# A change to a kernel

A Trainium2 kernel in raw Bass. Each change is traced through the code before it is run; then its result is given, and at the end why.

## The inputs

From the reference program:

~~~python
D_MODEL = 2048
BATCH = 1
SEQ = 256
DEPTH = 2
DEC_BATCH = 8
DEC_SEQ = 8
PAST_LEN = 2048
PAGE_SIZE = 128
N_EVEN = (DEPTH + 1) // 2
N_ODD = DEPTH // 2
EPS = 1e-6
CONV_W = 4
W_LRU = D_MODEL // 2
LRU_BLOCKS = 16
LRU_BS = W_LRU // LRU_BLOCKS
LRU_C = 8.0
H_GLA = 4
DK_GLA = D_MODEL // (4 * H_GLA)
DV_GLA = D_MODEL // (2 * H_GLA)
GLA_RANK = 16
GLA_TAU = 16.0
GLA_CHUNK = 64
_HK = H_GLA * DK_GLA
_HV = H_GLA * DV_GLA
SPLIT0 = (W_LRU, 2 * W_LRU, 2 * W_LRU + _HK, 2 * W_LRU + 2 * _HK, 2 * W_LRU + 2 * _HK + _HV, 2 * W_LRU + 2 * _HK + 2 * _HV)
IN0_COLS = 2 * W_LRU + 2 * _HK + 2 * _HV + GLA_RANK
MIX0 = W_LRU + _HV
M_PROJ = 2
D_INNER = M_PROJ * D_MODEL
H_M = 4
DH_M = D_INNER // H_M
QKV_BS = 4
M_CHUNK = 64
N_GROUPS = 4
E_PER_GROUP = 4
N_EXPERTS = N_GROUPS * E_PER_GROUP
TOP_K_FINE = 2
D_EXPERT = 256
kernel_name = 'hawk_gla_mlstm_hmoe_step'
~~~

The reference program's inputs, by name, type and shape:

~~~text
x_prompt: float32 [1, 256, 2048]
x_sample: float32 [8, 8, 2048]
state_lru_conv: float32 [1, 8, 3, 1024]
state_lru_h: float32 [1, 8, 1024]
state_gla_S: float32 [1, 8, 4, 128, 256]
state_mlstm_conv: float32 [1, 8, 3, 4096]
state_mlstm_C: float32 [1, 8, 4, 1024, 1024]
state_mlstm_n: float32 [1, 8, 4, 1024]
state_mlstm_m: float32 [1, 8, 4]
norm_mix_g: float32 [2, 2048]
norm_ffn_g: float32 [2, 2048]
norm_final_g: float32 [2048]
l0_w_in: float32 [1, 2048, 5136]
l0_lru_conv_w: float32 [1, 4, 1024]
l0_lru_conv_b: float32 [1, 1024]
l0_lru_wa: float32 [1, 16, 64, 64]
l0_lru_ba: float32 [1, 1024]
l0_lru_wx: float32 [1, 16, 64, 64]
l0_lru_bx: float32 [1, 1024]
l0_lru_lam: float32 [1, 1024]
l0_gla_wa2: float32 [1, 16, 512]
l0_gla_ba2: float32 [1, 512]
l0_gla_norm_g: float32 [1, 1024]
l0_w_out: float32 [1, 2048, 2048]
l1_w_up: float32 [1, 2048, 8192]
l1_conv_w: float32 [1, 4, 4096]
l1_conv_b: float32 [1, 4096]
l1_wq: float32 [1, 1024, 4, 4]
l1_wk: float32 [1, 1024, 4, 4]
l1_wv: float32 [1, 1024, 4, 4]
l1_w_ig: float32 [1, 12288, 4]
l1_b_ig: float32 [1, 4]
l1_w_fg: float32 [1, 12288, 4]
l1_b_fg: float32 [1, 4]
l1_skip: float32 [1, 4096]
l1_norm_g: float32 [1, 4096]
l1_w_down: float32 [1, 4096, 2048]
moe_w_rg: float32 [2, 2048, 4]
moe_b_rg: float32 [2, 4]
moe_w_re: float32 [2, 2048, 16]
moe_b_re: float32 [2, 16]
moe_w_gate: float32 [2, 16, 2048, 256]
moe_w_up: float32 [2, 16, 2048, 256]
moe_w_down: float32 [2, 16, 256, 2048]
~~~

## The kernel

This version passes the check below. Parts that the changes do not touch are left out, as marked.

~~~python
from contextlib import ExitStack, contextmanager
import concourse.bass as bass
from concourse import mybir
ALU = mybir.AluOpType
ACT = mybir.ActivationFunctionType
AX_X = mybir.AxisListType.X
F32 = mybir.dt.float32
BF16 = mybir.dt.bfloat16
I32 = mybir.dt.int32
P = 128
D = 2048
T_P = 256
B = 8
T_S = 8
T = T_P + B * T_S
TILES = [(0, 128), (128, 128), (256, 64)]
EPS = 1e-6
CW = 4
DC = D // P
W_LRU = 1024
LC = W_LRU // P
# ... lines 22 to 29 left out
IC = DI // P
DH = DI // H
HC = DH // P
NE, NG, EG = 16, 4, 4
FE = 256
CONV0 = (IN0C + 1) * T
GC = 32
# ... lines 37 to 39 left out
KPS = 4
TPB = 4
SPL = 3
ROWS72 = SPL * SPL * T_S
CAP = 64
OVER = 10
# ... lines 46 to 49 left out
PARAM_TILES = [
# ... lines 51 to 65 left out
    def __init__(self, nc, count=150):
# ... lines 67 to 75 left out
                def _(pool):
                    pool.sem_clear(range(min(numbers), max(numbers) + 1))
# ... lines 78 to 82 left out
def signal(m, name):
    yield m.signals.take()
    m.signals.held -= 1
class Mem:
    def __init__(self, nc, ctx):
        self.signals = Signals(nc)
        def sb(name, shape, dt=F32):
            return ctx.enter_context(nc.sbuf_tensor(name, shape, dt))
        self.x = sb("x_resid", [P, DC, T])
        self.xn = sb("x_norm", [P, DC * T])
        self.ring = sb("ring", [P, NSLOT * SLOT])
        self.arena = sb("arena", [P, 21600])
        self.ident = sb("ident", [P, P])
        self.identb = sb("identb", [P, P], BF16)
        self.ones = sb("ones", [P, P])
        self.causal = sb("causal", [P, P])
        self.causal32 = sb("causal32", [P, P])
        self.causal8 = sb("causal8", [64, 64])
        self.prm = sb("params", [P, len(PARAM_TILES) * P])
        self.decay = sb("decay", [P, 2 * LC])
        self.keep32 = sb("keep32", [P, T])
        self.small = sb("small", [P, 1088])
        self.rows = sb("gate_rows", [4, 7 * T])
        self.spare = sb("spare", [P, 2560])
        self.route = sb("route", [P, 2 * NE + OVER + CAP + 2 * PAIRS + 1 + 3])
# ... lines 108 to 113 left out
        self.psum = ctx.enter_context(nc.psum_tensor("psum", [P, 8, 512], F32))
        self.XN = self.xn[:, :].rearrange("p (c t) -> p c t", t=T)
def view(buf, at, *shape):
    n = 1
    for s in shape:
        n *= s
    v = buf[:, at:at + n]
    if len(shape) == 1:
        return v
    names = "abcd"[:len(shape)]
# ... lines 124 to 212 stand in the diff
        self.sq = view(m.arena, 20480, 2, T)
        self.rstd = view(m.arena, 20480 + 2 * T, T)
        self.squared, self.summed, self.root, self.normed = (
            ctx.enter_context(signal(m, name)) for name in ("squared", "summed", "root", "normed"))
    def scalar(self, act):
        for c in range(DC):
            if c >= 2:
                act.wait_ge(self.summed, c - 1)
            act.activation(self.sq[:, c % 2, :], self.m.x[:, c, :], ACT.Square).then_inc(self.squared, 1)
        act.wait_ge(self.root, 1)
        act.activation(self.rstd, self.rstd, ACT.Sqrt).then_inc(self.root, 1)
    def tensor(self, pe):
        for c in range(DC):
            pe.wait_ge(self.squared, c + 1)
            pe.matmul(self.m.psum[:, 7, 0:T], self.m.ones[:, :], self.sq[:, c % 2, :], start=(c == 0),
                      stop=(c == DC - 1)).then_inc(self.summed, 1)
    def vector(self, dve):
        dve.wait_ge(self.summed, DC)
        dve.tensor_scalar(self.rstd, self.m.psum[:, 7, 0:T], 1.0 / D, EPS, ALU.mult, ALU.add).then_inc(self.root, 1)
        dve.wait_ge(self.root, 2)
        dve.reciprocal(self.rstd, self.rstd)
        dve.drain()
        for c in range(DC):
            dve.scalar_tensor_tensor(self.out[:, c, :], self.m.x[:, c, :], param(self.m, self.gain, self.at + c),
                                     self.rstd, ALU.mult, ALU.mult).then_inc(self.normed, 1)
def linear(nc, m, weights, kc, rhs, copy_to=None, conv=None, norm=None, stored=None):
# ... lines 239 to 245 left out
    with ExitStack() as ctx:
# ... lines 247 to 253 left out
        norm = Norm(m, ctx, *norm, m.XN) if norm else None
        block = ctx.enter_context(nc.Block())
# ... lines 256 to 317 left out
        def _(dve):
            if norm:
                norm.vector(dve)
            if copy_to is not None:
                def convolve_pass(i, groups):
                    for cb in range(groups):
                        dve.wait_ge(by_act[cb], i * TPB + 2 * TPB)
                        conv.convolve(dve, (i * cbs + cb) * TPB, TPB).then_inc(by_dve[cb], 1)
# ... lines 326 to 338 left out
                        x = m.x[:, bass.ds(n, 1), :].squeeze(1)
                        dve.tensor_tensor(x, x, ps, ALU.add).then_inc(by_dve[cb], 1)
class Conv:
    def __init__(self, m, xin, xout, chunks, w_name, b_name, passes, silu, leave=0):
# ... lines 343 to 380 stand in the diff
            for k in range(count):
                c = first + k
                x, y = (v[:, bass.ds(c, 1), :].squeeze(1) for v in (self.xin, self.xout))
                w = self.m.prm[:, bass.ds(c + (self.w + j * self.chunks), 1)]
                if d == 0:
                    dve.tensor_scalar(y[:, 0:T_P], x[:, 0:T_P], w, self.m.prm[:, bass.ds(c + self.b, 1)], ALU.mult,
# ... lines 387 to 390 left out
                last = dve.scalar_tensor_tensor(ys[:, :, d:T_S], xs[:, :, 0:T_S - d], w, ys[:, :, d:T_S], ALU.mult,
# ... lines 392 to 398 left out
        def _(dve):
            for i in range(1 + B):
                end = T_P + i * T_S
                dve.tensor_copy(cols[:, i * 3 * chunks:(i + 1) * 3 * chunks].rearrange("p (r c) -> p c r", r=3),
                                xin[:, :, end - 3:end])
# ... lines 404 to 406 left out
def moe(nc, m, I, layer):
    xn = m.XN
# ... lines 409 to 411 left out
    tmp = [view(m.small, 96 + 16 * i, 3, 4) for i in range(10)]
# ... lines 413 to 418 left out
    spare, upto, moved = (view(m.small, 592 + 16 * i, NE) for i in range(3))
# ... lines 420 to 437 left out
    x_tok = view(m.arena, 8192, 3, D)
# ... lines 439 to 442 left out
    x_in = [view(m.xn, 2048, D), view(m.arena, 16384, D)]
# ... lines 444 to 455 left out
    with ExitStack() as ctx:
# ... lines 457 to 460 left out
        before = {"x_landed": [layer * 16 * (PAIRS - PAIRS // 2), layer * 16 * (PAIRS // 2)],
                  "y_stored": layer * PAIRS * 16, "y_landed": layer * 32}
# ... lines 463 to 469 left out
        norm = Norm(m, ctx, "norm_ffn_g", layer * DC, xn)
        block = ctx.enter_context(nc.Block())
# ... lines 472 to 616 left out
        def _(pe):
# ... lines 618 to 658 left out
            for j, (t0, n) in enumerate(TILES):
                for g in range(4):
# ... lines 661 to 666 left out
                    for c in range(4):
                        at = (4 * g + c) * P
# ... lines 669 to 673 left out
        def _(act):
# ... lines 675 to 677 left out
            for i in range(12):
# ... lines 679 to 681 left out
                rows = x_tok[0:n, j, :].rearrange("t (c q k) -> t q k c", c=DC, q=DC)[:, 4 * g:4 * g + 4]
# ... lines 683 to 869 left out
def store_columns(nc, m, columns, n, dram_rows):
    stage = view(m.xn, 0, 8, P)
    tiles = [(i, min(P, n - i)) for i in range(0, n, P)]
    with signal(m, "turned") as turned, signal(m, "copied") as copied, signal(m, "stored") as stored, \
            nc.Block() as block:
        @block.tensor
        def _(pe):
            for i, (a, k) in enumerate(tiles):
                pe.transpose(m.psum[0:k, i, 0:P], columns[:, a:a + k], m.ident[:, :]).then_inc(turned, 1)
        @block.scalar
        def _(act):
            for i, (a, k) in enumerate(tiles):
                act.wait_ge(turned, i + 1)
                act.copy(stage[0:k, i, :], m.psum[0:k, i, 0:P]).then_inc(copied, 1)
        @block.sync
        def _(sp):
            stores = 0
            for i, (a, k) in enumerate(tiles):
                sp.wait_ge(copied, i + 1)
                for lo, hi, rows in dram_rows:
                    f, t = max(lo, a), min(hi, a + k)
                    if f < t:
                        sp.dma_start(rows[f - lo:t - lo, :], stage[f - a:t - a, i, :]).then_inc(stored, 16)
                        stores += 1
            sp.wait_ge(stored, 16 * stores)
def first_projection(nc, m, I, O):
# ... lines 896 to 902 stand in the diff
    wa = view(m.arena, 15700, LC, P)
    wx = view(m.arena, 16800, LC, P)
    wt = view(m.arena, 18200, DC, RANK)
    r, g, a = (view(m.ring, 2560 * i, LC, T) for i in range(3))
    b, h = view(m.spare, 0, LC, T), xc
    ga = proj[:, GA:GA + LC]
    c8 = m.decay[:, 0:LC]
    tl = m.decay[:, LC:2 * LC]
    lam = m.prm[:, PCOL["l0_lru_lam"]:PCOL["l0_lru_lam"] + LC]
    h0 = m.prm[:, PCOL["state_lru_h"]:PCOL["state_lru_h"] + B * LC].rearrange("p (b c) -> p c b", b=B)
# ... lines 913 to 917 left out
    ab = view(m.spare, 0, H, T)
# ... lines 919 to 921 left out
    row_tiles = [(cols, 0, P), (cols, P, 27 * LC - P), (hl, 0, 9 * LC)]
    p_conv, s_conv = (O[n].rearrange("a b r (c p) -> (a b r c) p", p=P) for n in ("p_lru_conv", "s_lru_conv"))
    p_h, s_h = (O[n].rearrange("a b (c p) -> (a b c) p", p=P) for n in ("p_lru_h", "s_lru_h"))
    def cut(v, w):
# ... lines 926 to 944 stand in the diff
        @block.sync
# ... lines 946 to 953 stand in the diff
            for w, name in ((wa, "l0_lru_wa"), (wx, "l0_lru_wx")):
                src = I[name].rearrange("a (c two) i o -> two i (a c) o", two=2)
                sp.dma_start(w[0:64, :, 0:64], src[0]).then_inc(gates_in, 16)
                sp.dma_start(w[64:128, :, 64:128], src[1]).then_inc(gates_in, 16)
# ... lines 958 to 965 left out
            for q in range(B):
                sp.dma_start(ss[:, q, :, :], I["state_gla_S"][0, q].rearrange("h d e -> d h e")).then_inc(states_in, 16)
            sp.wait_ge(rows_kept, 3)
            n = 3 * LC
            sp.dma_start(p_conv, stage[0:n, 0, :]).then_inc(rows_stored, 16)
            sp.dma_start(s_conv[0:P - n, :], stage[n:P, 0, :]).then_inc(rows_stored, 16)
            sp.dma_start(s_conv[P - n:, :], stage[0:27 * LC - P, 1, :]).then_inc(rows_stored, 16)
            sp.dma_start(p_h, stage[0:LC, 2, :]).then_inc(rows_stored, 16)
            sp.dma_start(s_h, stage[LC:9 * LC, 2, :]).then_inc(rows_stored, 16)
            sp.wait_ge(rows_stored, 5 * 16)
            sp.wait_ge(states_in, 16 * B)
        @block.tensor
        def _(pe):
            def group(i):
                for s in range(SLOTS):
# ... lines 981 to 987 stand in the diff
                            mm = pe.matmul(m.psum[:, t, 0:T], slots[:, s, k, t * P:(t + 1) * P], m.XN[:, KPS * s + k, :],
                                           start=(s == 0 and k == 0), stop=(s == SLOTS - 1 and k == KPS - 1))
                            if s == SLOTS - 1 and k == KPS - 1:
                                mm.then_inc(w_done, 1)
                    if s < SLOTS - 1:
                        mm.then_inc(used[s], 1)
# ... lines 994 to 1001 stand in the diff
                mm = pe.matmul(m.psum[0:RANK, 4, 0:T], wt[:, k, :], m.XN[:, k, :], start=(k == 0), stop=(k == DC - 1))
            mm.then_inc(tail_done, 1)
            group(2)
            pe.wait_ge(gates_in, 64)
# ... lines 1006 to 1020 left out
            pe.wait_ge(w2_in, 16)
# ... lines 1022 to 1024 left out
            mm.then_inc(z_done, 1)
            group(7)
            group(8)
            pe.wait_ge(cols_made, 2)
            pe.wait_ge(z_made, 1)
            for i, (src, at, k) in enumerate(row_tiles):
                mm = pe.transpose(m.psum[0:k, 4, i * P:(i + 1) * P], src[:, at:at + k], m.ident[:, :])
            mm.then_inc(rows_turned, 1)
            group(9)
        @block.scalar
        def _(act):
            def keep(i):
                for t in range(TPB):
                    act.wait_ge(w_done, TPB * i + t + 1)
                    act.copy(proj[:, TPB * i + t, :], m.psum[:, t, 0:T]).then_inc(w_kept, 1)
            def sigmoid(q, dst, chunks):
                for c in chunks:
# ... lines 1042 to 1052 stand in the diff
            act.copy(proj[0:RANK, AL, :], m.psum[0:RANK, 4, 0:T]).then_inc(tail_kept, 1)
            keep(2)
            sigmoid(0, r, range(0, 4))
            keep(3)
# ... lines 1057 to 1068 left out
            act.activation(b, b, ACT.Sqrt, scale=-1.0).then_inc(om, 1)
            act.activation(ga, ga, ACT.Gelu_apprx_tanh).then_inc(ge, 1)
            keep(6)
            keep(7)
            act.wait_ge(z_made, 1)
            act.activation(ab, ab, ACT.Exp, scale=-1.0)
            act.drain()
            act.activation(ab, ab, ACT.Ln, bias=1.0).then_inc(lnd, 1)
            act.wait_ge(dd, 1)
            act.activation(qe, t1, ACT.Exp)
            act.activation(ke, t1, ACT.Exp, scale=-1.0)
            act.activation(qi, bc, ACT.Exp).then_inc(ee, 1)
            act.wait_ge(dd, 2)
            act.activation(kh, t1, ACT.Exp)
            act.activation(ebl, ebl, ACT.Exp).then_inc(ee, 1)
            keep(8)
            act.wait_ge(rows_turned, 1)
            for i, (_, _, k) in enumerate(row_tiles):
                act.copy(stage[0:k, i, :], m.psum[0:k, 4, i * P:(i + 1) * P]).then_inc(rows_kept, 1)
# ... lines 1088 to 1096 stand in the diff
            dve.tensor_tensor(c8, c8, tl, ALU.add)
            dve.drain()
            dve.tensor_scalar(c8, c8, -8.0, None, ALU.mult)
            for i in range(2):
                dve.wait_ge(w_kept, TPB * (i + 1))
                conv.convolve(dve, TPB * i, TPB).then_inc(convolved, 1)
            xa = proj[:, XA:XA + LC]
            for i in range(1 + B):
                end = T_P + i * T_S
                dve.tensor_copy(cols[:, i * 3 * LC:(i + 1) * 3 * LC].rearrange("p (r c) -> p c r", r=3),
                                xa[:, :, end - 3:end])
            dve.drain().then_inc(cols_made, 1)
            dve.wait_ge(expd, 2 + 2 * LC)
            dve.drain().then_inc(sig, 1)
            dve.tensor_tensor(g, g, xc, ALU.mult)
            dve.wait_ge(pwr, LC)
# ... lines 1113 to 1115 left out
            dve.wait_ge(pwr, 2 * LC)
# ... lines 1117 to 1167 left out
def gla(nc, m, I, O, stored):
# ... lines 1169 to 1181 left out
    rstd = view(m.small, 592, 10)
    def state(h, c):
# ... lines 1184 to 1191 left out
    with ExitStack() as ctx:
        (v_turned, v_kept, k_turned, k_kept, scored, masked, blocks_made, queries_made, keys_made, upd, taken, o_done, squared, reduced, var,
         root, inverted, intra, scaled_act, scaled_dve, turned, gated) = (ctx.enter_context(signal(m, n)) for n in names)
        block = ctx.enter_context(nc.Block())
        @block.sync
        def _(sp):
            for b in range(B):
                sp.wait_ge(taken, 8 * b + 8)
                sp.dma_start(O["s_gla_S"][0, b].rearrange("h d e -> d h e"), ss[:, b, :, :]).then_inc(stored, 16)
            sp.dma_start(O["p_gla_S"][0, 0].rearrange("h d e -> d h e"), sp_).then_inc(stored, 16)
# ... lines 1202 to 1274 left out
        def _(act):
            gg = proj[:, GG:GG + 8]
            act.activation(gg, gg, ACT.Silu)
            for j, (t0, n) in enumerate(TILES):
                bank = (5, 0, 2)[j]
# ... lines 1280 to 1301 left out
        def _(dve):
# ... lines 1303 to 1308 left out
            for h in range(H):
                dve.wait_ge(scored, h + 1)
                for j, (t0, n) in enumerate(TILES):
                    mask = m.causal8 if j == 2 else m.causal32
                    last = dve.tensor_tensor(att[0:n, h, j, 0:n], m.psum[0:n, h, j * P:j * P + n], mask[0:n, 0:n], ALU.mult)
                last.then_inc(masked, 1)
            for b in range(B):
                t0 = T_P + T_S * b
                last = dve.tensor_copy(qm[:, :, b, T_S * (b % 4):T_S * (b % 4 + 1)], qi[:, :, t0:t0 + T_S])
# ... lines 1318 to 1363 left out
def final_norm(nc, m, O):
    y = view(m.arena, 0, DC, T)
    y_tok = view(m.arena, DC * T, 3, D)
    with ExitStack() as ctx:
        norm = Norm(m, ctx, "norm_final_g", 0, y)
        turned, copied, stored = (ctx.enter_context(signal(m, n)) for n in ("turned", "copied", "stored"))
        block = ctx.enter_context(nc.Block())
        @block.tensor
        def _(pe):
            norm.tensor(pe)
            q = 0
            for j, (t0, n) in enumerate(TILES):
                for g in range(4):
                    pe.wait_ge(norm.normed, 4 * g + 4)
                    if q >= 8:
                        pe.wait_ge(copied, q - 7)
                    for c in range(4):
                        mm = pe.transpose(m.psum[0:n, q % 8, c * P:(c + 1) * P], y[:, 4 * g + c, t0:t0 + n], m.ident[:, :])
                    mm.then_inc(turned, 1)
                    q += 1
        @block.scalar
        def _(act):
            norm.scalar(act)
            q = 0
            for j, (t0, n) in enumerate(TILES):
                for g in range(4):
                    act.wait_ge(turned, q + 1)
                    act.copy(y_tok[0:n, j, g * 512:(g + 1) * 512], m.psum[0:n, q % 8, :]).then_inc(copied, 1)
                    q += 1
        @block.vector
        def _(dve):
            norm.vector(dve)
        @block.sync
        def _(sp):
            outs = [O["y_prompt"][0, 0:P, :], O["y_prompt"][0, P:T_P, :], O["y_sample"].rearrange("b t d -> (b t) d")]
            for j, (t0, n) in enumerate(TILES):
                sp.wait_ge(copied, 4 * (j + 1))
                sp.dma_start(outs[j], y_tok[0:n, j, :]).then_inc(stored, 16)
            sp.wait_ge(stored, 48)
class HeadNorm:
# ... lines 1404 to 1409 left out
        self.summed, self.centred, self.sqd, self.root = summed, centred, sqd, root
# ... lines 1411 to 1413 left out
    def sum(self, pe):
        for c in range(HC):
            mm = pe.matmul(self.m.psum[:, 6, 0:T], self.m.ones[:, :], self.x[:, c, :], start=(c == 0),
                           stop=(c == HC - 1))
        mm.then_inc(self.summed, 1)
# ... lines 1419 to 1456 left out
def gates_and_z(nc, m, I, O, conv, xm, xc, wq, wk, wv, blk, bg, bgf, u_col, m0, wc_row, ml, wcol, n0):
    NW = 3 * IC
# ... lines 1459 to 1481 left out
    with ExitStack() as ctx:
# ... lines 1483 to 1493 left out
        block = ctx.enter_context(nc.Block())
        @block.sync
        def _(sp):
# ... lines 1497 to 1508 left out
            src = I["state_mlstm_n"].rearrange("a b h (c p) -> (a b h c) p", p=P)
# ... lines 1510 to 1549 left out
        def _(pe):
# ... lines 1551 to 1597 left out
            for i, (a, k) in enumerate(row_tiles):
                bank = 7 if i < 4 else 4
# ... lines 1600 to 1617 left out
        def _(act):
# ... lines 1619 to 1648 left out
            for i, (a, k) in enumerate(row_tiles):
                bank = 7 if i < 4 else 4
# ... lines 1651 to 1662 left out
        def _(dve):
# ... lines 1664 to 1677 left out
            for o in range(QB):
                dve.wait_ge(spread, o + 1)
                dst = total if o == 0 else term
                for i, w in enumerate((wq, wk, wv)):
                    for e in range(2):
                        rows = m.psum[:, 4 + 2 * (o % 2) + e, 0:4 * NW].rearrange("p (g n) -> p g n", g=4)
# ... lines 1684 to 1735 left out
def mlstm(nc, m, I, O):
    xm = view(m.arena, 0, IC, T)
    xc = view(m.arena, IC * T, IC, T)
    conv = Conv(m, xm, xc, IC, "l1_conv_w", "l1_conv_b", IC // (2 * TPB), True, leave=1)
# ... lines 1740 to 1784 left out
    for h in range(H):
        xm_h, xc_h = xm[:, h * HC:(h + 1) * HC], xc[:, h * HC:(h + 1) * HC]
        with ExitStack() as ctx:
            expanded, prod, kept, v_kept, summed, centred, sqd, root, z_landed = (ctx.enter_context(signal(m, n)) for n in (
# ... lines 1789 to 1792 left out
            def _(sp):
                if norm:
                    norm.load_z(sp)
                    sp.wait_ge(z_landed, 16)
            @block.vector
            def _(dve):
                def keep_v(chunks):
                    for c in chunks:
                        dve.wait_ge(prod, 3 * c + 3)
                        dve.tensor_copy(xm_h[:, c, :], m.psum[:, 3 * (c % 2) + 2, 0:T]).then_inc(v_kept, 1)
                expand(dve, h, range(0, 4), expanded)
                if norm:
                    norm.centre(dve)
                expand(dve, h, range(4, HC), expanded)
                keep_v(range(HC))
                if norm:
                    norm.variance(dve)
                    norm.invert(dve)
            @block.scalar
            def _(act):
                def keep_qk(chunks):
                    for c in chunks:
                        for i, dst in enumerate((q_f, k_f)):
                            act.wait_ge(prod, 3 * c + i + 1)
                            act.activation(dst[:, c, :], m.psum[:, 3 * (c % 2) + i, 0:T], ACT.Copy,
                                           scale=1.0 if i == 0 else DH ** -0.5).then_inc(kept, 1)
                keep_qk(range(0, 3))
                if norm:
                    norm.square(act)
                keep_qk(range(3, HC))
                if norm:
                    norm.take_root(act)
# ... lines 1825 to 1869 left out
            def _(act):
                for a in range(3):
                    n = TILES[a][1]
                    act.wait_ge(arg, a + 1)
                    act.activation(s_t[a][0:n, :], s_t[a][0:n, :], ACT.Exp, scale=-1.0).then_inc(weight, 1)
# ... lines 1875 to 1916 left out
        with signal(m, "turned") as turned, signal(m, "copied") as copied, signal(m, "prompt_num") as prompt_num, \
                nc.Block() as block:
            @block.sync
            def _(sp):
                for c in range(HC - LAG):
                    sp.dma_start(c_slot[:, c, :], c_in[0, h, c]).then_inc(landed[c], 16)
                if h:
                    load_down(sp, 0)
            @block.tensor
            def _(pe):
# ... lines 1927 to 1931 left out
                for j, (t0, n) in enumerate(TILES[0:2]):
                    if j:
                        pe.wait_ge(copied, 1)
                    for c in range(HC):
                        bank = (6, 0)[j] + c // 4
# ... lines 1937 to 1946 left out
            def _(pool):
                pool.memset(ones_at, 1.0)
                pool.drain()
                pool.affine_select(ones_at, ones_at, [[-T_S, B], [1, 64]], ALU.is_ge, 0.0, base=0, channel_multiplier=0)
                pool.drain()
                pool.affine_select(ones_at, ones_at, [[T_S, B], [-1, 64]], ALU.is_ge, 0.0, base=T_S - 1,
                                   channel_multiplier=0)
            @block.scalar
            def _(act):
                for j, (t0, n) in enumerate(TILES):
                    act.wait_ge(turned, j + 1)
                    act.copy(vt[0:n, j, :], m.psum[0:n, 2 * j:2 * j + 2, :].rearrange("p a b -> p (a b)")).then_inc(copied, 1)
                for j in range(2):
                    bank = (6, 0)[j]
                    act.wait_ge(turned, 4 + j)
                    act.copy(kt[:, j, :], m.psum[:, bank:bank + 2, :].rearrange("p a b -> p (a b)")).then_inc(copied, 1)
            @block.vector
            def _(dve):
# ... lines 1965 to 1971 left out
                def split(source, rep, outer):
                    for i in range(SPL):
                        dve.tensor_copy(p16, source if i == 0 else rest)
                        dve.drain()
                        if i < SPL - 1:
                            dve.tensor_tensor(rest, source if i == 0 else rest, p16, ALU.subtract)
                        for j in range(SPL):
                            r = (i * SPL + j if outer else j * SPL + i) * T_S
                            dve.tensor_copy(rep[:, :, :, r:r + T_S], p16.rearrange("p c (b t) -> p c b t", b=B))
                        dve.drain()
# ... lines 1982 to 1991 left out
        with states as ctx:
            stored = [ctx.enter_context(signal(m, f"state_stored{c}")) for c in range(HC)]
            turned = ctx.enter_context(signal(m, "turned"))
# ... lines 1995 to 2011 left out
            def at(i, odd, each, more=0):
# ... lines 2013 to 2044 left out
            def _(pool):
                def one_sequence(b):
                    t0 = 32 * (b // 4)
                    mask = columns[:, b, t0:t0 + 32].unsqueeze(1).to_broadcast([P, HC, 32])
                    pool.tensor_tensor(q_one[b % 2], q_f[:, :, T_P + t0:T_P + t0 + 32], mask,
                                       ALU.mult).then_inc(queries, 1)
                pool.tensor_copy(columns, ones_at)
                pool.drain()
                pool.wait_ge(read, 1)
                for b in range(B):
                    if b >= 2:
                        pool.wait_ge(read, b)
                    one_sequence(b)
# ... lines 2058 to 2166 left out
        norm = HeadNorm(m, xm, xc, H - 1, summed, centred, sqd, root, z_landed)
        @block.sync
        def _(sp):
            norm.load_z(sp)
        @block.tensor
        def _(pe):
            norm.sum(pe)
            norm.sum_squares(pe)
        @block.scalar
        def _(act):
            norm.square(act)
            norm.take_root(act)
        @block.vector
        def _(dve):
            norm.centre(dve)
            norm.variance(dve)
            norm.invert(dve)
            dve.wait_ge(z_landed, 16)
            norm.apply(dve)
    store_columns(nc, m, n_new.rearrange("p b h c -> p (b h c)"), 9 * H * HC, [
        (0, H * HC, O["p_m_n"].rearrange("a b h (c p) -> (a b h c) p", p=P)),
        (H * HC, 9 * H * HC, O["s_m_n"].rearrange("a b h (c p) -> (a b h c) p", p=P))])
    linear(nc, m, I["l1_w_down"][0][(H - 1) * DH:, :], HC, lambda k: xm[:, (H - 1) * HC + k, :])
def build(nc, I, O):
# ... lines 2191 to 2197 stand in the diff
            linear(nc, m, I["l0_w_out"][0], DC, lambda k: proj[:, GA + k if k < 8 else GG + k - 8, :], stored=stored)
        moe(nc, m, I, 0)
        mlstm(nc, m, I, O)
        moe(nc, m, I, 1)
        final_norm(nc, m, O)
INS = """x_prompt x_sample state_lru_conv state_lru_h state_gla_S state_mlstm_conv state_mlstm_C state_mlstm_n
state_mlstm_m norm_mix_g norm_ffn_g norm_final_g l0_w_in l0_lru_conv_w l0_lru_conv_b l0_lru_wa l0_lru_ba l0_lru_wx
# ... lines 2205 to 2221 left out
    for name, shape in OUTS:
# ... lines 2223 to 2226 left out
~~~

## The check

Each version is built for the chip and then run in the instruction-level simulator with its race detector on. The run must end, and the outputs must be finite and agree with the reference within bounds. A version can fail by a data race, a semaphore race, a deadlock, NaN or inf, wrong values, a read of memory that it has not written, or a refusal by the build. The simulator fills memory that was never written with NaN and refuses most reads of bytes that still belong to an earlier tile.

## Change 1, to the kernel above

~~~diff
--- before.py
+++ after.py
@@ -124,89 +124,45 @@
     return v.rearrange(f"p ({' '.join(names)}) -> p {' '.join(names)}", **dict(zip(names[1:], shape[1:])))
 def param(m, name, i=0):
     return m.prm[:, PCOL[name] + i:PCOL[name] + i + 1]
-def setup(nc, m, I):
-    x_tok = view(m.arena, 0, 3, D)
-    prow = view(m.arena, 3 * D, len(PARAM_TILES), P)
-    with signal(m, "rows_in") as rows_in, signal(m, "consts") as consts, signal(m, "turned") as turned, \
-            signal(m, "copied") as copied, nc.Block() as block:
-        @block.sync
-        def _(sp):
-            sp.dma_start(x_tok[:, 0:2, :], I["x_prompt"].rearrange("a (j p) d -> p (a j) d", p=P)).then_inc(rows_in, 16)
-            sp.dma_start(x_tok[0:64, 2, :], I["x_sample"].rearrange("b t d -> (b t) d")).then_inc(rows_in, 16)
-            for i, tile in enumerate(PARAM_TILES):
-                at = 0
-                for name, k in tile:
-                    src = I[name]
-                    letters = " ".join("abcd"[:len(src.shape)])
-                    src = src.rearrange(f"{letters} -> ({letters})") if len(src.shape) > 1 else src
-                    sp.dma_start(prow[at:at + k, i, :], src.rearrange("(k p) -> k p", p=P)).then_inc(rows_in, 16)
-                    at += k
-        @block.gpsimd
-        def _(pool):
-            pool.memset(m.ones[:, :], 1.0)
-            pool.memset(m.causal32[:, :], 1.0)
-            pool.drain()
-            pool.affine_select(m.ident[:, :], m.ones[:, :], [[1, P]], ALU.is_equal, 0.0, base=0, channel_multiplier=-1)
-            pool.affine_select(m.causal[:, :], m.ones[:, :], [[1, P]], ALU.is_ge, 0.0, base=0, channel_multiplier=-1)
-            pool.drain()
-            pool.affine_select(m.causal32[:, :].rearrange("p (a b) -> p a b", b=GC),
-                               m.causal[:, :].rearrange("p (a b) -> p a b", b=GC),
-                               [[-GC, P // GC], [0, GC]], ALU.is_ge, 0.0, base=0, channel_multiplier=1)
-            pool.affine_select(m.causal8[:, :].rearrange("p (a b) -> p a b", b=T_S),
-                               m.causal[0:64, 0:64].rearrange("p (a b) -> p a b", b=T_S),
-                               [[-T_S, B], [0, T_S]], ALU.is_ge, 0.0, base=0, channel_multiplier=1)
-            pool.memset(m.keep32[:, :], 1.0)
-            pool.drain()
-            pool.memset(m.keep32[:, 0:T_P:GC], 0.0)
-            pool.memset(m.keep32[:, T_P:T:T_S], 0.0)
-            pool.tensor_copy(m.identb[:, :], m.ident[:, :])
-            pool.drain().then_inc(consts, 1)
-        @block.tensor
-        def _(pe):
-            pe.wait_ge(consts, 1)
-            pe.wait_ge(rows_in, 16 * (2 + sum(len(t) for t in PARAM_TILES)))
-            for c in range(DC):
-                if c >= 8:
-                    pe.wait_ge(copied, c - 7)
-                for j, (t0, n) in enumerate(TILES):
-                    last = pe.transpose(m.psum[:, c % 8, t0:t0 + n], x_tok[0:n, j, c * P:(c + 1) * P],
-                                        m.ident[0:n, 0:n])
-                last.then_inc(turned, 1)
-            for i, tile in enumerate(PARAM_TILES):
-                k = sum(n for _, n in tile)
-                pe.wait_ge(copied, DC - 8 + i + 1)
-                pe.transpose(m.psum[:, i, 0:k], prow[0:k, i, :], m.ident[0:k, 0:k]).then_inc(turned, 1)
-        @block.scalar
-        def _(act):
-            for c in range(DC):
-                act.wait_ge(turned, c + 1)
-                act.copy(m.x[:, c, :], m.psum[:, c % 8, 0:T]).then_inc(copied, 1)
-            for i, tile in enumerate(PARAM_TILES):
-                k = sum(n for _, n in tile)
-                act.wait_ge(turned, DC + i + 1)
-                act.copy(m.prm[:, i * P:i * P + k], m.psum[:, i, 0:k]).then_inc(copied, 1)
-        @block.vector
-        def _(dve):
-            dve.wait_ge(consts, 1)
-            count = m.route[:, 2 * NE:2 * NE + OVER]
-            dve.tensor_tensor_scan(count, m.ones[:, 0:OVER], m.ones[:, 0:OVER], 0.0, ALU.mult, ALU.add)
-            dve.tensor_tensor_scan(m.route[:, 0:NE], m.ones[:, 0:NE], m.ones[:, 0:NE], 0.0, ALU.mult, ALU.add)
-            dve.drain()
-            dve.tensor_scalar(count, count, -1.0, None, ALU.add)
-            dve.tensor_scalar(m.route[:, NE:2 * NE], m.route[:, 0:NE], -float(CAP), float(CAP * NE), ALU.mult, ALU.add)
-            dve.drain()
-            dve.tensor_scalar(m.route[:, 0:NE], m.route[:, 0:NE], float(CAP), -float(CAP + 1), ALU.mult, ALU.add)
-            rank_in, first, token = (m.route[:, a:a + n] for a, n in ((42, CAP), (42 + CAP, 27), (69 + CAP, 3)))
-            dve.tensor_tensor_scan(rank_in, m.ones[:, 0:CAP], m.ones[:, 0:CAP], 0.0, ALU.mult, ALU.add)
-            dve.tensor_tensor_scan(first, m.ones[:, 0:27], m.ones[:, 0:27], 0.0, ALU.mult, ALU.add)
-            dve.tensor_reduce(token[:, 0:1], m.causal[:, :], AX_X, ALU.add)
-            dve.drain()
-            dve.tensor_scalar(rank_in, rank_in, -1.0, None, ALU.add)
-            dve.tensor_scalar(first, first, float(CAP), -float(CAP), ALU.mult, ALU.add)
-            dve.tensor_scalar(token[:, 0:1], token[:, 0:1], -1.0, float(P), ALU.mult, ALU.add)
-            dve.drain()
-            for j in (1, 2):
-                dve.tensor_scalar(token[:, j:j + 1], token[:, 0:1], float(P * j), None, ALU.add)
+def constants(m, pool, consts):
+    pool.memset(m.ones[:, :], 1.0)
+    pool.memset(m.causal32[:, :], 1.0)
+    pool.drain()
+    pool.affine_select(m.ident[:, :], m.ones[:, :], [[1, P]], ALU.is_equal, 0.0, base=0, channel_multiplier=-1)
+    pool.affine_select(m.causal[:, :], m.ones[:, :], [[1, P]], ALU.is_ge, 0.0, base=0, channel_multiplier=-1)
+    pool.drain()
+    pool.affine_select(m.causal32[:, :].rearrange("p (a b) -> p a b", b=GC),
+                       m.causal[:, :].rearrange("p (a b) -> p a b", b=GC),
+                       [[-GC, P // GC], [0, GC]], ALU.is_ge, 0.0, base=0, channel_multiplier=1)
+    pool.affine_select(m.causal8[:, :].rearrange("p (a b) -> p a b", b=T_S),
+                       m.causal[0:64, 0:64].rearrange("p (a b) -> p a b", b=T_S),
+                       [[-T_S, B], [0, T_S]], ALU.is_ge, 0.0, base=0, channel_multiplier=1)
+    pool.memset(m.keep32[:, :], 1.0)
+    pool.drain()
+    pool.memset(m.keep32[:, 0:T_P:GC], 0.0)
+    pool.memset(m.keep32[:, T_P:T:T_S], 0.0)
+    pool.tensor_copy(m.identb[:, :], m.ident[:, :])
+    pool.drain().then_inc(consts, 1)
+def route_tables(m, dve):
+    count = m.route[:, 2 * NE:2 * NE + OVER]
+    dve.tensor_tensor_scan(count, m.ones[:, 0:OVER], m.ones[:, 0:OVER], 0.0, ALU.mult, ALU.add)
+    dve.tensor_tensor_scan(m.route[:, 0:NE], m.ones[:, 0:NE], m.ones[:, 0:NE], 0.0, ALU.mult, ALU.add)
+    dve.drain()
+    dve.tensor_scalar(count, count, -1.0, None, ALU.add)
+    dve.tensor_scalar(m.route[:, NE:2 * NE], m.route[:, 0:NE], -float(CAP), float(CAP * NE), ALU.mult, ALU.add)
+    dve.drain()
+    dve.tensor_scalar(m.route[:, 0:NE], m.route[:, 0:NE], float(CAP), -float(CAP + 1), ALU.mult, ALU.add)
+    rank_in, first, token = (m.route[:, a:a + n] for a, n in ((42, CAP), (42 + CAP, 27), (69 + CAP, 3)))
+    dve.tensor_tensor_scan(rank_in, m.ones[:, 0:CAP], m.ones[:, 0:CAP], 0.0, ALU.mult, ALU.add)
+    dve.tensor_tensor_scan(first, m.ones[:, 0:27], m.ones[:, 0:27], 0.0, ALU.mult, ALU.add)
+    dve.tensor_reduce(token[:, 0:1], m.causal[:, :], AX_X, ALU.add)
+    dve.drain()
+    dve.tensor_scalar(rank_in, rank_in, -1.0, None, ALU.add)
+    dve.tensor_scalar(first, first, float(CAP), -float(CAP), ALU.mult, ALU.add)
+    dve.tensor_scalar(token[:, 0:1], token[:, 0:1], -1.0, float(P), ALU.mult, ALU.add)
+    dve.drain()
+    for j in (1, 2):
+        dve.tensor_scalar(token[:, j:j + 1], token[:, 0:1], float(P * j), None, ALU.add)
 class Norm:
     def __init__(self, m, ctx, gain, at, out):
         self.m, self.gain, self.at, self.out = m, gain, at, out
@@ -343,38 +299,49 @@
         self.m, self.xin, self.xout, self.chunks, self.passes, self.silu = m, xin, xout, chunks, passes, silu
         self.w, self.b = PCOL[w_name], PCOL[b_name]
         self.leave = leave
+    def load_state(self, sp, state, rows, state_in):
+        sp.dma_start(rows[0:24, :], state.rearrange("a b r d -> (a b r) d")).then_inc(state_in, 16)
+    def turn_state(self, pe, rows, bank, turned):
+        half = min(self.chunks, 16)
+        for c in range(self.chunks):
+            mm = pe.transpose(self.m.psum[:, bank + c // half, (c % half) * 24:(c % half) * 24 + 24],
+                              rows[0:24, c * P:(c + 1) * P], self.m.ident[0:24, 0:24])
+        mm.then_inc(turned, 1)
+    def spread_bias(self, dve):
+        n = self.chunks
+        dve.tensor_copy(self.xout[:, :, T_P:T],
+                        self.m.prm[:, self.b:self.b + n].unsqueeze(2).to_broadcast([P, n, B * T_S]))
+        dve.drain()
+    def add_state(self, dve, bank, tmp):
+        m, n, half = self.m, self.chunks, min(self.chunks, 16)
+        new = self.xout[:, :, T_P:T].rearrange("p c (b t) -> p c b t", b=B)
+        for j in range(CW - 1):
+            k = CW - 1 - j
+            for g in range(n // half):
+                st = m.psum[:, bank + g, 0:24 * half].rearrange("p (c b r) -> p c b r", b=B, r=3)
+                w = m.prm[:, self.w + j * n + g * half:self.w + j * n + (g + 1) * half]
+                part = tmp[:, g * half:(g + 1) * half, :, 0:k]
+                for r in range(k):
+                    dve.tensor_tensor(part[:, :, :, r], st[:, :, :, j + r],
+                                      w.unsqueeze(2).to_broadcast([P, half, B]), ALU.mult)
+            dve.drain()
+            dve.tensor_tensor(new[:, :, :, 0:k], new[:, :, :, 0:k], tmp[:, :, :, 0:k], ALU.add)
+            dve.drain()
     def begin(self, nc, state, rows, tmp):
-        m, n, half = self.m, self.chunks, min(self.chunks, 16)
+        m = self.m
         with signal(m, "state_in") as state_in, signal(m, "turned") as turned, nc.Block() as block:
             @block.sync
             def _(sp):
-                sp.dma_start(rows[0:24, :], state.rearrange("a b r d -> (a b r) d")).then_inc(state_in, 16)
+                self.load_state(sp, state, rows, state_in)
             @block.tensor
             def _(pe):
                 pe.wait_ge(state_in, 16)
-                for c in range(n):
-                    mm = pe.transpose(m.psum[:, c // half, (c % half) * 24:(c % half) * 24 + 24],
-                                      rows[0:24, c * P:(c + 1) * P], m.ident[0:24, 0:24])
-                mm.then_inc(turned, 1)
+                self.turn_state(pe, rows, 0, turned)
             @block.vector
             def _(dve):
-                new = self.xout[:, :, T_P:T].rearrange("p c (b t) -> p c b t", b=B)
-                dve.tensor_copy(self.xout[:, :, T_P:T],
-                                m.prm[:, self.b:self.b + n].unsqueeze(2).to_broadcast([P, n, B * T_S]))
-                dve.drain()
+                self.spread_bias(dve)
                 dve.wait_ge(turned, 1)
-                for j in range(CW - 1):
-                    k = CW - 1 - j
-                    for g in range(n // half):
-                        st = m.psum[:, g, 0:24 * half].rearrange("p (c b r) -> p c b r", b=B, r=3)
-                        w = m.prm[:, self.w + j * n + g * half:self.w + j * n + (g + 1) * half]
-                        part = tmp[:, g * half:(g + 1) * half, :, 0:k]
-                        for r in range(k):
-                            dve.tensor_tensor(part[:, :, :, r], st[:, :, :, j + r],
-                                              w.unsqueeze(2).to_broadcast([P, half, B]), ALU.mult)
-                    dve.drain()
-                    dve.tensor_tensor(new[:, :, :, 0:k], new[:, :, :, 0:k], tmp[:, :, :, 0:k], ALU.add)
-                    dve.drain()
+                self.add_state(dve, 0, tmp)
     def convolve(self, dve, first, count):
         for j in reversed(range(CW)):
             d = CW - 1 - j
@@ -896,7 +863,12 @@
     proj = view(m.arena, 0, IN0C + 1, T)
     xc = view(m.arena, CONV0, LC, T)
     conv = Conv(m, proj[:, XA:XA + LC], xc, LC, "l0_lru_conv_w", "l0_lru_conv_b", 1, False)
-    conv.begin(nc, I["state_lru_conv"], view(m.arena, 18200, W_LRU), view(m.ring, 0, LC, B, 3))
+    x_tok = view(m.arena, 0, 3, D)
+    prow = view(m.arena, 3 * D, len(PARAM_TILES), P)
+    state_rows = view(m.arena, 18460, W_LRU)
+    squares = [view(m.xn, 0, D), view(m.xn, D, D), view(m.spare, 0, D)]
+    rstd = view(m.arena, 21120, T)
+    rstd_tok = view(m.small, 1040, 3)
     GROUPS, SLOTS = IN0C * P // 512, 4
     w_p = I["l0_w_in"][0][:, 0:IN0C * P].rearrange("(g k p) n -> p g k n", k=KPS, p=P)
     slots = view(m.ring, 8192, SLOTS, KPS, 512)
@@ -926,19 +898,32 @@
         return (v[:, :, 0:T_P].rearrange("p h (c l) -> p h c l", l=GC) if w == 0 else
                 v[:, :, T_P:T].rearrange("p h (c l) -> p h c l", l=T_S))
     names = """w_done w_kept convolved blank gates_in tail_in tail_done tail_kept negs expd prod sig pwr om lru_done ge cols_made
-    rows_turned rows_kept rows_stored w2_in z_done z_made lnd dd ee states_in""".split()
+    rows_turned rows_kept rows_stored w2_in z_done z_made lnd dd ee states_in
+    consts conv_in conv_turned prm_turned prm_kept x_turned x_kept squared var root inverted spread normed""".split()
     with ExitStack() as ctx:
         def sem(name):
             return ctx.enter_context(signal(m, name))
         landed = [sem(f"w_landed{s}") for s in range(SLOTS)]
         used = [sem(f"w_used{s}") for s in range(SLOTS - 1)]
+        x_in = [sem(f"x_in{j}") for j in range(3)]
+        prm_in = [sem(f"params_in{i}") for i in range(len(PARAM_TILES))]
         (w_done, w_kept, convolved, blank, gates_in, tail_in, tail_done, tail_kept, negs, expd, prod, sig, pwr, om, lru_done,
-         ge, cols_made, rows_turned, rows_kept, rows_stored, w2_in, z_done, z_made, lnd, dd, ee, states_in) = (
-            sem(n) for n in names)
-        norm = Norm(m, ctx, "norm_mix_g", 0, m.XN)
+         ge, cols_made, rows_turned, rows_kept, rows_stored, w2_in, z_done, z_made, lnd, dd, ee, states_in,
+         consts, conv_in, conv_turned, prm_turned, prm_kept, x_turned, x_kept, squared, var, root, inverted, spread,
+         normed) = (sem(n) for n in names)
         block = ctx.enter_context(nc.Block())
+        def load_params(engine, i):
+            at = 0
+            for name, k in PARAM_TILES[i]:
+                src = I[name]
+                letters = " ".join("abcd"[:len(src.shape)])
+                src = src.rearrange(f"{letters} -> ({letters})") if len(src.shape) > 1 else src
+                engine.dma_start(prow[at:at + k, i, :], src.rearrange("(k p) -> k p", p=P)).then_inc(prm_in[i], 16)
+                at += k
         @block.gpsimd
         def _(pool):
+            pool.memset(rstd_tok, 0.0)
+            constants(m, pool, consts)
             pool.memset(wa, 0.0)
             pool.memset(wx, 0.0)
             pool.drain().then_inc(blank, 1)
@@ -946,8 +931,15 @@
         def _(sp):
             def load(i, s):
                 sp.dma_start(slots[:, s, :, :], w_p[:, s, :, i * 512:(i + 1) * 512]).then_inc(landed[s], 16)
+            for j in range(2):
+                sp.dma_start(x_tok[:, j, :], I["x_prompt"][0, j * P:(j + 1) * P, :]).then_inc(x_in[j], 16)
+            sp.dma_start(x_tok[0:64, 2, :], I["x_sample"].rearrange("b t d -> (b t) d")).then_inc(x_in[2], 16)
+            load_params(sp, 1)
             for s in range(SLOTS):
                 load(0, s)
+            for i in range(2, len(PARAM_TILES)):
+                load_params(sp, i)
+            conv.load_state(sp, I["state_lru_conv"], state_rows, conv_in)
             sp.dma_start(wt, I["l0_w_in"][0][:, IN0C * P:IN0].rearrange("(k p) n -> p k n", p=P)).then_inc(tail_in, 16)
             sp.dma_start(wa2[0:RANK, :], I["l0_gla_wa2"].rearrange("a r n -> (a r) n")).then_inc(w2_in, 16)
             sp.wait_ge(blank, 1)
@@ -981,7 +973,7 @@
                     pe.wait_ge(landed[s], 16 * i + 16)
                     for k in range(KPS):
                         if i == 0:
-                            pe.wait_ge(norm.normed, KPS * s + k + 1)
+                            pe.wait_ge(normed, KPS * s + k + 1)
                         for t in range(TPB):
                             if i and s == 0 and k == 0:
                                 pe.wait_ge(w_kept, TPB * (i - 1) + t + 1)
@@ -994,8 +986,37 @@
             def gates(q, w, chunks):
                 for c in chunks:
                     pe.matmul(m.psum[:, 4 + c % 4, 0:T], w[:, c, :], xc[:, c, :], start=True, stop=True).then_inc(prod, 1)
-            norm.tensor(pe)
+            def turn_params(i):
+                k = sum(n for _, n in PARAM_TILES[i])
+                pe.wait_ge(prm_in[i], 16 * len(PARAM_TILES[i]))
+                pe.transpose(m.psum[:, i // 4, (i % 4) * P:(i % 4) * P + k], prow[0:k, i, :],
+                             m.ident[0:k, 0:k]).then_inc(prm_turned, 1)
+            pe.wait_ge(consts, 1)
+            for c in range(DC):
+                if c >= 3:
+                    pe.wait_ge(x_kept, c - 2)
+                for j, (t0, n) in enumerate(TILES):
+                    if c == 0:
+                        pe.wait_ge(x_in[j], 16)
+                    last = pe.transpose(m.psum[:, 4 + c % 3, t0:t0 + n], x_tok[0:n, j, c * P:(c + 1) * P],
+                                        m.ident[0:n, 0:n])
+                last.then_inc(x_turned, 1)
+                if c == 0:
+                    turn_params(0)
+                if c == 2:
+                    pe.wait_ge(inverted, 1)
+                    for j, (t0, n) in enumerate(TILES):
+                        mm = pe.matmul(m.psum[:, 2, t0:t0 + n], rstd_tok[0:n, j:j + 1].to_broadcast([n, P]),
+                                       m.ident[0:n, 0:n], start=True, stop=True)
+                    mm.then_inc(spread, 1)
+                if c == 8:
+                    for i in range(1, len(PARAM_TILES)):
+                        turn_params(i)
+            pe.wait_ge(conv_in, 16)
+            conv.turn_state(pe, state_rows, 7, conv_turned)
+            pe.wait_ge(prm_kept, len(PARAM_TILES))
             group(0)
+            pe.wait_ge(x_kept, DC)
             group(1)
             pe.wait_ge(tail_in, 16)
             for k in range(DC):
@@ -1042,11 +1063,29 @@
                     act.wait_ge(prod, q * LC + c + 1)
                     act.activation(dst[:, c, :], m.psum[:, 4 + c % 4, 0:T], ACT.Sigmoid,
                                    bias=param(m, ("l0_lru_ba", "l0_lru_bx")[q], c)).then_inc(expd, 1)
+            def keep_params(i):
+                k = sum(n for _, n in PARAM_TILES[i])
+                act.wait_ge(prm_turned, i + 1)
+                act.copy(m.prm[:, i * P:i * P + k], m.psum[:, i // 4, (i % 4) * P:(i % 4) * P + k]).then_inc(prm_kept, 1)
+            load_params(act, 0)
+            act.wait_ge(consts, 1)
+            for j, (t0, n) in enumerate(TILES):
+                act.wait_ge(x_in[j], 16)
+                act.activation(squares[j][0:n, :], x_tok[0:n, j, :], ACT.Square,
+                               accum_out=rstd_tok[0:n, j:j + 1]).then_inc(squared, 1)
+            keep_params(0)
+            act.wait_ge(var, 1)
+            act.activation(rstd_tok, rstd_tok, ACT.Sqrt).then_inc(root, 1)
+            for c in range(DC):
+                act.wait_ge(x_turned, c + 1)
+                act.copy(m.x[:, c, :], m.psum[:, 4 + c % 3, 0:T]).then_inc(x_kept, 1)
+                if c == 8:
+                    for i in range(1, len(PARAM_TILES)):
+                        keep_params(i)
             act.wait_ge(negs, 1)
             act.activation(tl, tl, ACT.Exp, scale=-1.0).then_inc(expd, 1)
             act.drain()
             act.activation(tl, tl, ACT.Ln, bias=1.0).then_inc(expd, 1)
-            norm.scalar(act)
             keep(0)
             keep(1)
             act.wait_ge(tail_done, 1)
@@ -1088,9 +1127,27 @@
             keep(9)
         @block.vector
         def _(dve):
+            dve.wait_ge(consts, 1)
+            route_tables(m, dve)
+            dve.wait_ge(squared, 3)
+            dve.tensor_scalar(rstd_tok, rstd_tok, 1.0 / D, EPS, ALU.mult, ALU.add).then_inc(var, 1)
+            dve.wait_ge(root, 1)
+            dve.reciprocal(rstd_tok, rstd_tok)
+            dve.drain().then_inc(inverted, 1)
+            dve.wait_ge(spread, 1)
+            dve.tensor_copy(rstd, m.psum[:, 2, 0:T])
+            dve.wait_ge(prm_kept, 1)
+            dve.drain()
+            for c in range(DC):
+                dve.wait_ge(x_kept, c + 1)
+                dve.scalar_tensor_tensor(m.XN[:, c, :], m.x[:, c, :], param(m, "norm_mix_g", c), rstd,
+                                         ALU.mult, ALU.mult).then_inc(normed, 1)
+            dve.wait_ge(prm_kept, len(PARAM_TILES))
             dve.scalar_tensor_tensor(tl, lam, -1.0, lam, ALU.mult, ALU.max)
             dve.drain().then_inc(negs, 1)
-            norm.vector(dve)
+            conv.spread_bias(dve)
+            dve.wait_ge(conv_turned, 1)
+            conv.add_state(dve, 7, view(m.ring, 0, LC, B, 3))
             dve.wait_ge(expd, 2)
             dve.tensor_scalar(c8, lam, -1.0, 0.0, ALU.mult, ALU.max)
             dve.drain()
@@ -2191,7 +2248,6 @@
     with ExitStack() as ctx:
         m = Mem(nc, ctx)
         proj = view(m.arena, 0, IN0C + 1, T)
-        setup(nc, m, I)
         first_projection(nc, m, I, O)
         with signal(m, "states_stored") as stored:
             gla(nc, m, I, O, stored)
~~~

### Trace

1. The diff in order.
 - `setup` is split: `constants` (Pool) and `route_tables` (DVE) become helpers; the loads, transposes and copies leave it.
 - `Conv.begin` is split into `load_state`, `turn_state` (bank argument), `spread_bias` and `add_state`.
 - `first_projection` views: `x_tok` arena 0..6144, `prow` from 6144, `state_rows` 18460..19484, `squares` in xn and spare, `rstd` 21120..21440, `rstd_tok` small 1040..1043. Thirteen named semaphores, three `x_in` and one `prm_in` per parameter tile are new.
 - Pool: memset of `rstd_tok`, then `constants`. SP: x, parameters and conv state loads around the weight loads.
 - PE: x transposes in banks 4 to 6, parameters in banks `i // 4`, spread in bank 2, conv state in bank 7.
 - ACT: squares with `accum_out`, parameter and x copies. DVE: tables, norm, conv state. The call to `setup` goes.

2. Sizes. W_LRU = 1024, so IN0C = 40 and `CONV0` = 41*320 = 13120; `xc` ends at 15680, `wa` is 15700..16724, `wx` 16800..17824, `wt` 18200..18456. `state_rows` starts four elements above `wt`. `rstd` lies in what the old Norm used (20480..21440). Lines 913 to 917 and 919 to 921, which place `wa2` and the stage, are left out, so overlap with those is not judged.

3. `x_tok` and `prow` alias `proj`. Can `keep(0)` overwrite rows still being read? It writes `proj` after `w_done`, incremented by `group(0)`, which PE issues after all its transposes; ACT's own reads in `squares` precede it. `prow` and `state_rows` are likewise consumed before `group(0)`. The alias holds.

4. Are `squares` in xn hit early by the norm? DVE writes `m.XN` only after `dve.wait_ge(squared, 3)`, so all three ACT writes have finished.

5. `rstd_tok`. Pool zeros it before `consts`; ACT waits `consts`, so column 2 rows 64 to 127 are 0 rather than unwritten, and become 1/sqrt(EPS), finite. ACT `squared` to 3, DVE `var`, ACT `root`, DVE reciprocal, `drain().then_inc(inverted, 1)`, PE. Every engine crossing has its own count.

6. Spread: stationary `rstd_tok[0:n, j:j+1].to_broadcast([n, P])`, moving `ident[0:n, 0:n]`, out [128, n] = rstd of token t on every partition. Three starts in bank 2 at columns 0, 128, 256: the Trainium skill's PSUM page says a start clears bits and not data, and nothing here accumulates. `group(0)` writes bank 2 only after `normed` is at least 1, which follows the DVE copy from bank 2.

7. Deadlock? PE runs c = 0, `turn_params(0)`, c = 1, c = 2, then waits `inverted`. ACT issues its own `load_params(act, 0)`, does squares, `keep_params(0)` (prm_turned 1 arrived at c = 0), waits `var`, roots. DVE needs `consts` 1 and `squared` 3 for `var`, and `root` 1 as well for `inverted`. `inverted` arrives. c = 3 waits x_kept 1, c = 15 waits x_kept 13. At c = 8 PE turns the remaining tiles, whose DMAs SP issues with no wait before them; ACT waits for them after its own c = 8 copy. DVE waits `prm_kept` for all tiles and gives `negs`; ACT waits `negs` after its loop. No cycle.

8. x banks `4 + c % 3`: c = 3 reuses bank 4 after x_kept 1; c = 15 uses bank 4 after x_kept 13, which is c = 12 copied. The tail matmul in bank 4 follows `pe.wait_ge(x_kept, DC)`. Bank 7 for conv: 8*24 = 192 columns, read by DVE before `convolved`. That the gates wait for `convolved` is in left-out lines.

9. Parameter banks. Before, tile i had bank i to itself: `m.psum[:, i, 0:k]`. Now `m.psum[:, i // 4, (i % 4) * P:...]` puts tiles 0 to 3 in bank 0. Can ACT read bank 0 while PE writes it? For tile 0: PE's next write there, tile 1 at c = 8, follows x_kept 6, and ACT's `keep_params(0)` is earlier in ACT's stream than those copies. Ordered.

10. For tiles 1, 2, 3 at c = 8: PE runs `turn_params(1)` (prm_turned 2), `turn_params(2)`, `turn_params(3)` with only `pe.wait_ge(prm_in[i], ...)` between them. ACT runs `act.wait_ge(prm_turned, 2)` and copies columns 128..255 of bank 0. Nothing makes PE wait for `prm_kept` before writing columns 256..383 of the same bank; the only such wait, `pe.wait_ge(prm_kept, len(PARAM_TILES))`, comes after all of them. So the PE write of tile 2 and the ACT read of tile 1 touch bank 0, all four quadrants, unordered.

11. Do disjoint columns save it? The PSUM page states that two engines on one bank and quadrant at once collide even at different columns, with wrong reads and an error. The bytes differ, yet the bank is the conflict unit.

12. Does timing keep them apart? SP issues tiles 2 onward behind four weight loads of 1 MiB each, so PE can sit waiting on `prm_in[2]` while ACT catches up at tile 1. Then tiles 2 and 3 arrive close together, and ACT's copy of 2 can run beside PE's transpose of 3. If all rows landed early, PE could finish the bank while ACT copies x chunk 8. No line decides.

13. Neighbouring patterns confirm the hazard: `row_tiles` and the four transposes per bank in `final_norm` increment once after the last write of the bank, and `turn_state` does too. Of these, `turn_params` alone signals part of a bank. The number of tiles is left out, but the params named by the code (l1_conv_w alone is 4*32 = 128 rows) need at least three tiles, so tiles 1 and 2 exist.

14. Remaining: DVE writes `rstd`, then drains before the loop; `norm_mix_g` being in tile 0 rests on left-out lines. `spread_bias` and `add_state` keep their drains. `c8`, `negs` and `expd` counts are unchanged. Semaphores held in this block come to about 57, under the 150 default.

15. Weighing: buffers, counts and waits close, and no value error appears. The fault found is the unordered ACT read and PE write in one PSUM bank at the parameter tiles. It depends on being met by the schedule or flagged by the detector, so a pass remains possible; the forecast is a bank conflict reported as a data race.

Verdict before the run: it fails with a data race (chance of passing: 36 in 100).

### Result

The version failed with a data race.

~~~text
PsumBankConflict: PSUM bank conflict (core 0): PE WRITE(psum) and the earlier Activation READ(psum) both use PSUM bank 0, partitions 0-31, and nothing orders them: the earlier instruction is Activation instruction #18 and engine PE is only synchronized with Activation instructions through #14.
Prior Instruction I-1098 : ACT TensorCopy wait:S[signal45]>=2 out=[dt.float32@params_set+128:[[640, 128], [1, 76]]] in=[dt.float32@psum_set+128:[[4096, 128], [1, 76]]]  update:S[signal46]++1
Current Instruction I-236 :  PE Matmult wait:S[signal12]>=16 out=[dt.float32@psum_set+256:[[4096, 128], [1, 64]]] in=[dt.float32@ident_set:[[128, 64], [1, 64]], dt.float32@arena_set+6400:[[21600, 64], [1, 128]]] start_tensor_calc=True stop_tensor_calc=True is_transpose=True tile_size=(64, 128) tile_position=(0, 0)  update:S[signal45]++1
~~~

## Trying a fix

Step 10 found this fault. PE's write at `psum_set+256` is tile 2's transpose (64 rows, `signal12`); ACT's read at +128 is tile 1's copy (76 rows, `signal45` at 2). PE knows ACT only through #14, the copy is #18. ACT must read after all the transposes.

~~~diff
--- before.py
+++ after.py
@@ -1066,5 +1066,5 @@
             def keep_params(i):
                 k = sum(n for _, n in PARAM_TILES[i])
-                act.wait_ge(prm_turned, i + 1)
+                act.wait_ge(prm_turned, len(PARAM_TILES) if i else 1)
                 act.copy(m.prm[:, i * P:i * P + k], m.psum[:, i // 4, (i % 4) * P:(i % 4) * P + k]).then_inc(prm_kept, 1)
             load_params(act, 0)
~~~

Copies of tiles 1 onward now start after PE's last parameter transpose, and `group(0)` reuses the banks only after every `prm_kept`. Tile 0 keeps its count of 1, as the norm needs it early. No cycle arises: PE's transposes at c = 8 wait only for DMAs. A fault hidden in left-out lines, such as an overlap of `state_rows` or a ninth tile in bank 2, is the main remaining risk, though an unlikely one. Chance of passing: 80 in 100.

The patched version passed the check.

The run confirms the order between PE's parameter transposes and ACT's copies; the patched version was not run on a chip. The fault is cured. Given up is any overlap of the copies from tile 1 on with later transposes, even of tiles in another bank, if any.

"ACT must read after all the transposes" is too strict: PE could wait on `prm_kept` before each write. A "ninth tile" is ruled out: the old `setup` put tile i in bank i, PSUM has eight banks, and the change leaves `PARAM_TILES` as it was.

## Why change 1 failed

The deciding rule is that PSUM is shared per bank and quadrant, not per byte, as the Trainium skill's PSUM page states. The old `setup` kept to it by giving parameter tile i its own bank i, so ACT's read of one tile and PE's write of the next never met.

A chip would be harmed whenever the two accesses overlap: the page says `PSUM_COLLISION` and wrong reads (not run).

The trace in hindsight. The forecast was right, by the right cause; step 10 decided it, step 11 supplied the bank rule.
Step 10, "copies columns 128..255" and "writing columns 256..383": the message gives 76 and 64 columns, so 128..203 and 256..319.
Step 14's "about 57" is not settled by the printed lines: 27 old names + 13 new + 4 `landed` + 3 `used` + 3 `x_in` = 50, plus one `prm_in` per tile, a number left out.
Arena 6400 in the message is the start of tile 2, which step 13 expected. The doubt in step 12 is settled: the checker reports the pair as unordered. The doubts in steps 2 and 14 about `wa2` and `norm_mix_g` rested on left-out lines; the patched version's pass reports no fault there.

To carry over. When several matmuls or transposes are packed into the same quadrants of one PSUM bank and each signals its reader separately, check that the next write to that bank waits for the reader of the previous part, or that the reader waits for the bank's last write, since disjoint columns do not separate two engines.
